# A change to a kernel

A Trainium2 kernel in raw Bass. Each change is traced through the code before it is run; then its result is given, and at the end why.

## The inputs

From the reference program:

~~~python
D_MODEL = 1024
BATCH = 1
SEQ = 256
DEPTH = 1
A_HEADS = 8
A_HEAD_DIM = 64
A_WIDTH = A_HEADS * A_HEAD_DIM
DILATED_PATTERNS = ((128, 1), (512, 4), (2048, 16))
BAND_BLOCK = 128
B_HEADS = 4
QK_NOPE_DIM = 128
QK_ROPE_DIM = 64
QK_HEAD_DIM = QK_NOPE_DIM + QK_ROPE_DIM
V_HEAD_DIM = 128
Q_LORA_RANK = 256
KV_LORA_RANK = 256
B_WIDTH = B_HEADS * V_HEAD_DIM
ROPE_THETA = 10000.0
Q_BLOCK = 128
MIX_WIDTH = A_WIDTH + B_WIDTH
IN_PROJ_WIDTH = 3 * A_WIDTH + Q_LORA_RANK + KV_LORA_RANK + QK_ROPE_DIM
NUM_BUCKETS = 32
MAX_DISTANCE = 2048
N_EXPERTS = 32
TOP_K = 4
D_FF = D_MODEL
SWIGLU_LIMIT = 7.0
SWIGLU_ALPHA = 1.702
EXPERT_BLOCK = 256
RMS_EPS = 1e-6
kernel_name = 'hybrid_dilated_mla_moe_block'
_drawn_inputs = setup_inputs
def setup_inputs(seed: int = 0) -> dict:
    key = jax.random.key(seed)
    ks = jax.random.split(key, 20)
    f32 = jnp.float32
    def nrm(k, shape, scale):
        return jax.random.normal(k, shape, f32) * scale
    def gain(k, shape):
        return 1.0 + 0.02 * jax.random.normal(k, shape, f32)
    L = DEPTH
    return {
        'x': nrm(ks[0], (BATCH, SEQ, D_MODEL), 1.0),
        'attn_norm_g': gain(ks[1], (L, D_MODEL)),
        'w_in': nrm(ks[2], (L, D_MODEL, IN_PROJ_WIDTH), D_MODEL ** -0.5),
        'a_q_norm_g': gain(ks[3], (L, A_HEAD_DIM)),
        'a_k_norm_g': gain(ks[4], (L, A_HEAD_DIM)),
        'rel_bias': nrm(ks[5], (NUM_BUCKETS, A_HEADS), 0.5),
        'q_a_norm_g': gain(ks[6], (L, Q_LORA_RANK)),
        'w_q_b': nrm(ks[7], (L, Q_LORA_RANK, B_HEADS * QK_HEAD_DIM), Q_LORA_RANK ** -0.5),
        'kv_a_norm_g': gain(ks[8], (L, KV_LORA_RANK)),
        'w_kv_b': nrm(ks[9], (L, KV_LORA_RANK, B_HEADS * (QK_NOPE_DIM + V_HEAD_DIM)), KV_LORA_RANK ** -0.5),
        'b_q_norm_g': gain(ks[10], (L, QK_HEAD_DIM)),
        'b_k_norm_g': gain(ks[11], (L, QK_HEAD_DIM)),
        'w_out': nrm(ks[12], (L, MIX_WIDTH, D_MODEL), MIX_WIDTH ** -0.5),
        'ffn_norm_g': gain(ks[13], (L, D_MODEL)),
        'router_w': nrm(ks[14], (L, D_MODEL, N_EXPERTS), D_MODEL ** -0.5),
        'router_b': nrm(ks[15], (L, N_EXPERTS), 0.01),
        'w_gate_up': nrm(ks[16], (L, N_EXPERTS, D_MODEL, 2 * D_FF), D_MODEL ** -0.5),
        'b_gate_up': nrm(ks[17], (L, N_EXPERTS, 2 * D_FF), 0.02),
        'w_down': nrm(ks[18], (L, N_EXPERTS, D_FF, D_MODEL), D_FF ** -0.5),
        'b_down': nrm(ks[19], (L, N_EXPERTS, D_MODEL), 0.02),
    }
def setup_inputs(seed=0):
    import zlib
    import numpy as np
    out = dict(_drawn_inputs(seed))
    spreads = {}
    factors = {'attn_norm_g': 3.108,
     'a_q_norm_g': 2.935,
     'a_k_norm_g': 6.662,
     'q_a_norm_g': 4.427,
     'b_q_norm_g': 3.984,
     'b_k_norm_g': 4.424,
     'b_gate_up': 5.194,
     'b_down': 21.341,
     'kv_a_norm_g': 3.209,
     'ffn_norm_g': 2.863,
     'router_b': 10.185}
    for name, (base, spread) in spreads.items():
        noise = np.random.default_rng([zlib.crc32(name.encode()), seed]).standard_normal(out[name].shape)
        drawn = base * np.exp(spread * noise) if base else spread * noise
        out[name] = jnp.asarray(drawn.astype(out[name].dtype))
    for name, factor in factors.items():
        out[name] = (out[name] * factor).astype(out[name].dtype)
    return out
~~~

## The kernel

This version passes the check below. Parts that the changes do not touch are left out, as marked.

~~~python
from contextlib import ExitStack
import numpy as np
import concourse.bass as bass
from concourse import mybir
F32 = mybir.dt.float32
BF16 = mybir.dt.bfloat16
I32 = mybir.dt.int32
ALU = mybir.AluOpType
ACT = mybir.ActivationFunctionType
AX = mybir.AxisListType.X
P = 128
SEQ, D = 256, 1024
TT = SEQ // P
KD = D // P
# ... lines 15 to 22 left out
EXPERTS, TOP_K, FF = 32, 4, 1024
# ... lines 24 to 29 left out
MAX_MORE = 16
MORE = MAX_MORE + 2
# ... lines 32 to 34 left out
NCHUNK, DCHUNK = 4, 2
# ... lines 36 to 38 left out
    before = np.triu(np.ones((P, P), np.float32), 1)
# ... lines 40 to 61 left out
class Steps:
    def __init__(self, sem, names):
        self.sem, self.names, self.next = sem, list(names), 0
# ... lines 65 to 67 left out
    def done(self, name, instruction):
        assert self.names[self.next] == name, (self.names[self.next], name)
        self.next += 1
        instruction.then_inc(self.sem, 1)
# ... lines 72 to 99 left out
        "b_gate_up": v["b_gate_up"][0].reshape(EXPERTS, 2, P, 2, 4).transpose(1, 3, 0, 2, 4).reshape(P, HALF),
        "w_down": v["w_down"][0],
        "b_down": v["b_down"][0],
    }
def layer_kernel(nc, x, x_t, vectors, rope_gains, w_ck_rows, w_q_rows, w_v_rows, rel_bias, w_q_b, w_kv_b, w_out0, w_out1, router_w,
                 w_gate_up, b_gate_up, w_down, b_down, c_all, c_count, out):
    with ExitStack() as ctx:
        def sb(name, shape, dt=F32):
            return ctx.enter_context(nc.sbuf_tensor(name, shape, dt))
        def sem(name):
            return ctx.enter_context(nc.semaphore(name))
        ring = sb("ring", [P, 2 * KD * 2 * FF])
        dring = sb("dring", [P, 2 * KD * D])
        GU = [ring[:, b * KD * 2 * FF:(b + 1) * KD * 2 * FF].rearrange("p (k n) -> p k n", k=KD) for b in range(2)]
        DN = [dring[:, b * KD * D:(b + 1) * KD * D].rearrange("p (k n) -> p k n", k=KD) for b in range(2)]
        late = dring[:, KD * D:]
        xs = late[:, 4096:6144].rearrange("p (t n) -> p t n", t=TT)
        hn = sb("hn", [P, TT, D])
        work = sb("work", [P, 4352])
        ident = sb("ident", [P, P])[:, :]
        iota = sb("iota", [P, 64])[:, :]
        eye3 = sb("eye3", [P, EXPERTS])[:, :]
        b_gu = sb("b_gu", [P, HALF])[:, :]
        st = sb("st", [P, 128])
        rt = sb("rt", [P, 192])
        vecs = sb("vecs", [P, 64])
        gains, ffn_gain_pk, router_bias = vecs[:, 0:24], vecs[:, 24:32], vecs[:, 32:64]
# ... lines 127 to 133 stand in the diff
            w0 += n
            return work[:, w0 - n:w0]
        GT, y_flat, xe_flat, sel_flat, selG_flat, hT, gu_flat = (wcut(n) for n in (256, 1024, 1024, 256, 256, 512, 1024))
        assert w0 == 4352
        y_sb = y_flat.rearrange("p (h n) -> p h n", h=2)
        xeT = xe_flat.rearrange("p (k j) -> p k j", k=KD)
        sel = sel_flat.rearrange("p (t j) -> p t j", t=TT)
        selG = selG_flat.rearrange("p (t j) -> p t j", t=TT)
        y_end = [y_sb[:, n, :] for n in range(2)]
        GT_end = [GT, sel_flat]
        g_sb, u_sb = gu_flat[:, 0:512], gu_flat[:, 512:1024]
        sqw = work[:, 0:1280]
        zeros = y_flat[:, 0:HALF]
        rope_flat = work[:, 2304:2816]
        rs0 = rope_flat[:, 0:256].rearrange("p (h r) -> p h r", h=B_HEADS)
        rs1 = rope_flat[:, 256:512].rearrange("p (h r) -> p h r", h=B_HEADS)
        hT_last = xe_flat[:, 0:512]
        w_router = hT[:, 0:256].rearrange("p (k e) -> p k e", k=KD)
        k_rot = hT[:, 256:384].rearrange("p (t r) -> p t r", t=TT)
        rope_g = hT[:, 384:512]
        part_logits = [hT[:, 256 + t * P:256 + (t + 1) * P] for t in range(TT)]
        gq_rope, gk_rope = hT[:, 384:448], hT[:, 448:512]
        causal = gu_flat[:, 0:256]
        cos2 = gu_flat[:, 256:384].rearrange("p (t r) -> p t r", t=TT)
        sin2 = gu_flat[:, 384:512].rearrange("p (t r) -> p t r", t=TT)
        before, ones = gu_flat[:, 640:768], gu_flat[:, 768:896]
        row_id, expert_id = gu_flat[:, 896:897], gu_flat[:, 897:897 + EXPERTS]
# ... lines 161 to 171 left out
        T = ring[:, KD * 2 * FF:]
# ... lines 173 to 190 left out
        counts = T[:, 512:512 + SEQ]
# ... lines 192 to 234 left out
        R = gu_flat
# ... lines 236 to 244 left out
        table = R[:, 480:480 + 3 * MORE]
        pairs = R[:, 560:561]
# ... lines 247 to 280 left out
        pe_steps, dve_steps, act_steps, pool_steps = sem("pe_steps"), sem("dve_steps"), sem("act_steps"), sem("pool_steps")
        def first_home(k):
            ps, at = ((ps_gate, 0), (ps_a, 0), (ps_b, 0), (ps_a, 2))[k // 2]
            return ps, (at + k % 2) * PAIR
        PE = Steps(pe_steps, list(first_done) + [n for n, _, _ in jobs[:-len(tail)] if n not in first_done] + list(tail_done) + ["cnt", "cum", "gateT", "table"])
        ACTS = Steps(act_steps,
                     ["sqx0", "sqx1"]
                     + [f"{n}{t}" for t in range(2) for n in ("pC", "pE", "pK", "sqc", "sqc_b", "sqe")]
                     + [f"{n}0" for n in ("qba", "qbb", "kva", "kvb", "sqq", "sqk", "pQ", "sqa")]
                     + [f"{n}1" for n in ("qba", "qbb", "kva", "kvb", "sqq", "sqk", "pQ", "sqa")]
                     + ["pV0"]
                     + [f"{n}{t}" for t in range(2) for n in ("tnk", "trq", "trk", "tak")]
                     + [f"e0{h}" for h in range(12)] + [f"e1{h}" for h in range(8)] + ["P00", "P01", "P02"]
                     + [f"e1{h}" for h in range(8, 12)] + ["pV1", "vA0", "P10", "P12", "P14", "vA1"]
                     + ["sq2_00", "sq2_10", "sq2_01", "hn0", "lgp0", "exp0", "sq2_11", "sq2_11r", "lgp1", "hn1a", "hn1", "exp1"])
        DVE = Steps(dve_steps,
                    ["busy"] + [f"xg{k}" for k in range(KD)] + ["rx0", "rx1", "ga", "gb", "rc0", "cT0", "rc1", "cT1"]
                    + [f"{n}{t}" for t in range(2) for n in ("sumq", "rq", "sumk", "addk", "rk", "sumA", "rAq", "rAk", "nscale", "kpe", "kscale")]
                    + [f"{n}{t}" for t in range(2) for n in ("tnq", "taq")]
                    + [f"s0h{h}" for h in range(0, 4)] + ["max00"] + [f"s0h{h}" for h in range(4, 8)] + ["max01"]
                    + [f"s0h{h}" for h in range(8, 12)] + ["max02"]
                    + [f"s1h{h}" for h in range(0, 4)] + ["max10", "rden0"] + [f"s1h{h}" for h in range(4, 8)] + ["max11", "rden10"]
                    + [f"s1h{h}" for h in range(8, 12)] + ["max12", "rden11", "n12", "n13", "vB0", "rden12", "n14", "n15"]
                    + ["P11", "P13", "P15", "vB1"]
                    + ["low", "low4", "first0"]
                    + ["oP00", "y_seed00", "oP10", "hT00", "y_seed10", "oP01", "hT10", "r20", "hT01", "y_seed01", "oP11", "lg0"]
                    + [f"{n}0" for n in ("max8_", "top", "rep", "mask", "nm1_")]
                    + ["oP11r", "hT11", "r2e", "hT11r", "r21", "posr0", "sel00", "lg1"]
                    + [f"{n}1" for n in ("max8_", "top", "rep", "mask", "nm1_")]
# ... lines 310 to 316 stand in the diff
                     + [f"{n}{t}" for t in range(2) for n in ("pc", "gk", "kc", "ks1", "ks2", "kadd")]
                     + [f"{n}{t}" for t in range(2) for n in ("gq", "qc", "qs1", "qs2", "qadd", "pq", "pk", "pa")]
                     + ["n00", "n01", "n02", "n10", "n11", "zero_G", "p20", "p21", "zero_y"])
        ld = {n: sem("ld_" + n) for n in ("xt0", "xt1", "xt4", "x0", "x1", "vecs", "rope_g", "ident", "const", "late", "wCE0", "wCK0", "wCK1", "wCK2", "wCK3", "wCK4",
                                          "wCK6", "wQ", "wV", "lora", "bias", "router", "wout0", "wout1", "b_gu", "b_dn")}
        st_out = sem("st_out")
        gu_loaded = [[sem(f"gu_loaded{b}{c}") for c in range(NCHUNK)] for b in range(2)]
        dn_loaded = [sem(f"dn_loaded{b}") for b in range(2)]
        gu_last = [[sem(f"gu_last{b}{c}") for c in range(NCHUNK)] for b in range(2)]
        gu_used, dn_used = sem("gu_used"), sem("dn_used")
        select_steps, sel_ready, onehot_ready = sem("select_steps"), sem("sel_ready"), sem("onehot_ready")
        xet_done, xet_ready = sem("xet_done"), sem("xet_ready")
        xet_first_done, xet_first_ready = sem("xet_first_done"), sem("xet_first_ready")
        gu_begun, gu_first, gu_half = sem("gu_begun"), sem("gu_first"), sem("gu_half")
        gt_done, gt_ready, gt_right = sem("gt_done"), sem("gt_ready"), sem("gt_right")
        gate_ready, up_ready, upgate_ready = sem("gate_ready"), sem("up_ready"), sem("upgate_ready")
        sig_ready, h_ready = sem("sig_ready"), sem("h_ready")
        t_done, hT_ready = sem("t_done"), sem("hT_ready")
        y_ready, y_final, out_ready = sem("y_ready"), sem("y_final"), sem("out_ready")
        dn_last, y_left, y_right, out_dve = sem("dn_last"), sem("y_left"), sem("y_right"), sem("out_dve")
        LAST_DOWN = tuple((0, r, 2) for r in range(0, KD, 2)) + ((1, 0, 2), (1, 2, 2)) + tuple((1, r, 1) for r in range(4, KD))
        dn_last_loaded = [sem(f"dn_last_loaded{n}") for n in range(len(LAST_DOWN))]
        SEL_OPS = 4
        def fill(t, c, n=1):
            return t[:, c * (KD // NCHUNK):(c + n) * (KD // NCHUNK), :]
        def gu_dram(e, c, n=1):
            w = w_gate_up[e] if isinstance(e, int) else w_gate_up[bass.ds(e, 1)].rearrange("a d f -> (a d) f")
            return w.rearrange("(p k) f -> p k f", k=KD)[:, c * (KD // NCHUNK):(c + n) * (KD // NCHUNK), :]
        def dn_whole(e):
            w = w_down[e] if isinstance(e, int) else w_down[bass.ds(e, 1)].rearrange("a d f -> (a d) f")
            return w.rearrange("(p k) f -> p k f", p=P)
        def dn_dram(e, c):
            return dn_whole(e)[:, c * (KD // DCHUNK):(c + 1) * (KD // DCHUNK), :]
        def dn_fill(b, c):
            return DN[b][:, c * (KD // DCHUNK):(c + 1) * (KD // DCHUNK), :]
        SLABS = ((0, 1), (1, 1), (2, 1), (3, 1), (4, 2), (6, 2))
        block = ctx.enter_context(nc.Block())
        @block.sync
        def _(sp):
# ... lines 356 to 399 left out
            def first_down(b, c, k0, n):
                sp.dma_start(dn_fill(b, c)[:, k0:k0 + n, :], dn_dram(b, c)[:, k0:k0 + n, :]).then_inc(dn_loaded[b], 16)
# ... lines 402 to 422 left out
            def expert(slot):
                if isinstance(slot, int):
                    return slot
                return sp.value_load(slot_e[0:1, bass.ds(slot, 1)], min_val=0, max_val=EXPERTS - 1)
            def fetch_first():
                e = [expert(b + 2) for b in range(2)]
                sp.wait_ge(gu_begun, 1)
                sp.dma_start(GU[0][:, 0, 0:FF], gu_dram(e[0], 0)[:, 0, 0:FF]).then_inc(gu_half, 16)
                for c in range(NCHUNK):
                    sp.wait_ge(gu_first, c + 1)
                    f0 = 0 if c else FF
                    sp.dma_start(fill(GU[0], c)[:, 0, f0:], gu_dram(e[0], c)[:, 0, f0:]).then_inc(gu_half, 16)
                    sp.wait_ge(gu_used, c + 1)
                    sp.dma_start(fill(GU[0], c)[:, 1:2, :], gu_dram(e[0], c)[:, 1:2, :]).then_inc(gu_loaded[0][c - c % 2], 16)
                for c in range(NCHUNK):
                    sp.wait_ge(gu_used, NCHUNK + c + 1)
                    sp.dma_start(fill(GU[1], c), gu_dram(e[1], c)).then_inc(gu_loaded[1][c - c % 2], 16)
                for n in range(2 * DCHUNK):
                    b, c = n // DCHUNK, n % DCHUNK
                    sp.wait_ge(dn_used, n + 1)
                    sp.dma_start(dn_fill(b, c), dn_dram(e[b], c)).then_inc(dn_loaded[b], 16)
            def fetch_second():
                for c in range(NCHUNK):
                    sp.wait_ge(gu_used, 2 * NCHUNK + c + 1)
                    sp.dma_start(fill(GU[0], c), gu_dram(4, c)).then_inc(gu_loaded[0][c - c % 2], 16)
                for c in range(0, NCHUNK, 2):
                    sp.wait_ge(gu_used, 3 * NCHUNK + c + 2)
                    sp.dma_start(fill(GU[1], c, 2), gu_dram(5, c, 2)).then_inc(gu_loaded[1][c], 16)
                sp.wait_ge(dn_used, 3 * DCHUNK)
                sp.dma_start(DN[0], dn_whole(4)).then_inc(dn_loaded[0], 16)
# ... lines 453 to 467 stand in the diff
                    for c in range(NCHUNK):
                        sp.wait_ge(gu_used, i * (2 * NCHUNK) + (b * NCHUNK + c + 1))
                        sp.dma_start(fill(GU[b], c), gu_dram(e[b], c)).then_inc(gu_last[b][c], 16)
                for n, (b, r, rows) in enumerate(LAST_DOWN):
                    c, k = r // 4, r % 4
                    if k == 0:
                        sp.wait_ge(dn_used, i * (2 * DCHUNK) + b * DCHUNK + c + 1)
                    sp.dma_start(dn_fill(b, c)[:, k:k + rows, :], dn_dram(e[b], c)[:, k:k + rows, :]).then_inc(dn_last_loaded[n], 16)
            fetch_first()
            sp.wait_ge(dve_steps, DVE.at("turns_less"))
# ... lines 478 to 485 stand in the diff
                    sp.wait_ge(out_dve if h == 0 else out_ready, t + 1)
                    half = slice(h * HALF, (h + 1) * HALF)
                    sp.dma_start(out[0, t * P:(t + 1) * P, half], y_out[:, t, half]).then_inc(st_out, 16)
            sp.wait_ge(st_out, 16 * 2 * TT)
        @block.tensor
        def _(pe):
            def begin(name):
                n = job_at[name]
                last_here = [m for m in range(n) if bank_at[m] == bank_at[n]][-1:]
                for m in last_here:
                    _, engine, step = jobs[m]
                    if engine == "dve":
                        pe.wait_ge(dve_steps, DVE.at(step))
                    else:
                        pe.wait_ge(act_steps, ACTS.at(step))
                return bank_of(name)
            def keep_busy(columns):
                nc.tensor.matmul(bank[7][:, 0:columns], zeros[:, 0:P], zeros[:, 0:columns], start=True, stop=True)
            pe.wait_ge(dve_steps, DVE.at("busy"))
            keep_busy(HALF)
            keep_busy(3 * P)
            def project(name, t, w, n):
                b = begin(name)
                for k in range(KD):
                    last = nc.tensor.matmul(b[:, 0:n], xT[:, k, t * P:(t + 1) * P], w[:, k, :], start=k == 0, stop=k == KD - 1)
                PE.done(name, last)
# ... lines 512 to 752 left out
                        last = half_row(b, k, u)
                return last
            def gate_up_piece(b, c):
                gate_up_rows(b, range(c * KD // NCHUNK, (c + 1) * KD // NCHUNK)).then_inc(gu_used, 1)
            def gate_up(i, b, pieces):
                for c in pieces:
                    if c % 2 == 0:
                        pe.wait_ge(gu_loaded[b][c], 48 if isinstance(i, int) else (i + (3 - b)) * 16)
                    pe.wait_ge(xet_ready, i * 2 + (1 if c < NCHUNK // 2 else 2))
                    gate_up_piece(b, c)
            def gate_up_first(b, pieces):
                for c in pieces:
                    pe.wait_ge(gu_loaded[b][c], 16)
                    gate_up_piece(b, c)
            def gate_up_last(i, b, pieces):
                for c in pieces:
                    pe.wait_ge(gu_last[b][c], 16)
                    pe.wait_ge(xet_ready, i * 2 + (1 if c < NCHUNK // 2 else 2))
                    gate_up_piece(b, c)
            def turn_hidden(n):
                pe.wait_ge(h_ready, n + 1)
                for c in range(4):
                    last = nc.tensor.transpose(ps_gate[:, c * P:(c + 1) * P], g_sb[:, c * P:(c + 1) * P], ident)
                last.then_inc(t_done, 1)
            def place_rows(i):
                pe.wait_ge(sel_ready, i * 2 + 1)
                pe.wait_ge(up_ready, i * 2 + 2)
# ... lines 780 to 787 stand in the diff
                            last = nc.tensor.matmul(down_of[b][64 * h:64 * h + 64, :], hT[:, o:o + SLOT], DN[b][:, c * 4 + k, h * HALF:(h + 1) * HALF],
                                                    start=c == 0 and k == 0, stop=c == DCHUNK - 1 and k == 3)
# ... lines 790 to 797 stand in the diff
                gather(range(0, 4)).then_inc(xet_done, 1)
                gather(range(4, KD)).then_inc(xet_done, 1)
# ... lines 800 to 807 stand in the diff
                        pe.wait_ge(gu_loaded[0][k // 2], 16)
                    gate_up_rows(0, range(k, k + 1)).then_inc(used, 1)
                pe.wait_ge(gu_loaded[0][0], 16)
                pe.wait_ge(xet_first_ready, 1)
                for u, used in ((0, gu_begun), (1, gu_first)):
                    half_row(0, 0, u).then_inc(used, 1)
                first_row(1, gu_used)
                pe.wait_ge(xet_first_ready, 2)
                first_row(2, gu_first)
                gather_first(range(4, 6), 1).then_inc(xet_done, 1)
                first_row(3, gu_used)
                pe.wait_ge(xet_ready, 1)
                first_row(4, gu_first)
                gather_first(range(6, KD), 1).then_inc(xet_done, 1)
                nc.tensor.matmul(cnt_ps, mask[:, 0, :], ones[:, 0:1], start=True, stop=False)
                PE.done("cnt", nc.tensor.matmul(cnt_ps, mask[:, 1, :], ones[:, 0:1], start=False, stop=True))
                first_row(5, gu_used)
                pe.wait_ge(dve_steps, DVE.at("x3"))
                PE.done("cum", nc.tensor.matmul(cum_ps, before[0:EXPERTS, 0:EXPERTS], extra[0:EXPERTS, :], start=True, stop=True))
                pe.wait_ge(xet_ready, 2)
                first_row(6, gu_first)
                pe.wait_ge(onehot_ready, 1)
                add_bias(0)
                pe.wait_ge(dve_steps, DVE.at("gate1"))
                for t in range(TT):
                    last = nc.tensor.transpose(gate_ps[:, t * P:(t + 1) * P], gate[:, t, :], ident)
                PE.done("gateT", last)
                pe.wait_ge(dve_steps, DVE.at("tE"))
                PE.done("table", nc.tensor.matmul(table_ps, ones[0:EXPERTS, :], table_in, start=True, stop=True))
                first_row(7, gu_used)
                pe.wait_ge(dve_steps, DVE.at("table"))
                pe.wait_ge(y_ready, 1)
                gate_up_first(1, range(0, 2))
                pe.wait_ge(onehot_ready, 2)
                add_bias(1)
                turn_hidden(0)
                gate_up_first(1, range(2, 4))
                pe.wait_ge(ld["b_dn"], 16)
# ... lines 846 to 852 stand in the diff
                gate_up(i, 0, range(2, 4))
                pe.wait_ge(y_ready, i * 2 + 1)
                scatter()
                gate_up(i, 1, range(0, 2))
                pe.wait_ge(onehot_ready, i * 2 + 2)
                add_bias(1)
# ... lines 859 to 865 stand in the diff
            def last_pair(i):
                gate_up_last(i, 0, range(0, 2))
                pe.wait_ge(onehot_ready, i * 2 + 1)
                add_bias(0)
                gate_up_last(i, 0, range(2, 4))
                pe.wait_ge(y_ready, i * 2 + 1)
                scatter()
                gate_up_last(i, 1, range(0, 2))
                pe.wait_ge(onehot_ready, i * 2 + 2)
                add_bias(1)
                turn_hidden(i * 2)
                gate_up_last(i, 1, range(2, 4))
                pe.wait_ge(hT_ready, i * 2 + 1)
                down_last(0, range(0, 6), ps_up, hT)
                turn_hidden(i * 2 + 1)
                place_rows(i)
                down_last(0, range(6, 8), ps_up, hT)
                pe.wait_ge(gt_ready, i + 1)
                pe.wait_ge(gt_right, 1)
                pe.wait_ge(hT_ready, i * 2 + 2)
                down_last(1, range(0, 4), ps_b, hT_last)
                for t in range(TT):
                    scatter_end(0, t, 0, HALF, 1)
                down_last(1, range(4, 8), ps_b, hT_last)
                for t in range(TT):
                    for q in range(2):
                        last = scatter_end(1, t, q * 256, (q + 1) * 256, 2 + q)
                    last.then_inc(y_final, 1)
            def scatter_end(n, t, c0, c1, copied):
                for h in range(2):
                    half, cols = slice(64 * h, 64 * h + 64), slice(c0, c1)
                    pe.wait_ge((y_left, y_right)[h], copied)
                    last = nc.tensor.matmul(y_acc[t][h][:, cols], GT_end[n][half, t * P:(t + 1) * P], y_end[n][half, cols],
                                            start=False, stop=n == 1, skip_group_check=True)
                return last
            def down_last(b, rows, ps, h_sb):
                for r in rows:
                    c, k = r // 4, r % 4
                    for n, (piece_b, piece_r, _) in enumerate(LAST_DOWN):
                        if (piece_b, piece_r) == (b, r):
                            pe.wait_ge(dn_last_loaded[n], 16)
                    o = k * P + c * SLOT
                    for h in range(2):
                        last = nc.tensor.matmul(ps[64 * h:64 * h + 64, :], h_sb[:, o:o + SLOT], DN[b][:, r, h * HALF:(h + 1) * HALF],
                                                start=r == 0, stop=r == KD - 1)
                if rows[-1] == KD - 1:
                    last.then_inc(dn_last, 1)
            first_pair()
# ... lines 914 to 922 stand in the diff
            def own(name):
                act.wait_ge(act_steps, ACTS.at(name))
            def square_x(t):
                act.wait_ge(ld[f"x{t}"], 16)
                ACTS.done(f"sqx{t}", nc.scalar.activation(sq[:, 0:D], xs[:, t, :], ACT.Square, scale=float(D) ** -0.5, accum_out=r_x[:, t:t + 1]))
                own(f"sqx{t}")
            def scaled(name, o, n, r):
                act.wait_ge(pe_steps, PE.at(name))
                ACTS.done(name, nc.scalar.activation(o, bank_of(name)[:, 0:n], ACT.Copy, scale=r))
            def first_parts(t):
                act.wait_ge(pool_steps, POOL.at(f"px{t}"))
                scaled(f"pC{t}", pr[:, t, C_COL:C_COL + CE_HALF], CE_HALF, r_x[:, t:t + 1])
                scaled(f"pE{t}", pr[:, t, C_COL + CE_HALF:IN_W], CE_HALF, r_x[:, t:t + 1])
                scaled(f"pK{t}", pr[:, t, 512:1024], 512, r_x[:, t:t + 1])
            def square_latent(t):
                own(f"pE{t}")
                for g, n in ((0, "sqc"), (1, "sqc_b")):
                    ACTS.done(f"{n}{t}", nc.scalar.activation(sq[:, 0:LORA], pr[:, t, C_COL + g * LORA:C_COL + (g + 1) * LORA], ACT.Square,
                                                              scale=float(LORA) ** -0.5, accum_out=r_c[:, t, g:g + 1]))
                    own(f"{n}{t}")
                ACTS.done(f"sqe{t}", nc.scalar.activation(sq[:, 0:ROPE], pr[:, t, KPE_COL:IN_W], ACT.Square, accum_out=s_kpe[:, t:t + 1]))
                own(f"sqe{t}")
            square_x(0)
            act.dma_start(rope_g, rope_gains[:, :]).then_inc(ld["rope_g"], 16)
            act.dma_start(counts, c_count[:, :]).then_inc(ld["bias"], 16)
            act.dma_start(bias_a, rel_bias.rearrange("p (h t) -> p h t", h=A_HEADS)).then_inc(ld["bias"], 16)
# ... lines 949 to 1000 left out
            def square(t, g, part=None):
                name = f"{t}{g}r" if part else f"{t}{g}"
                act.wait_ge(dve_steps, DVE.at(f"oP{name}"))
                cols = slice(g * HALF, (g + 1) * HALF) if part is None else slice(g * HALF + part * 256, g * HALF + (part + 1) * 256)
                at = g + (part or 0)
                ACTS.done(f"sq2_{name}", nc.scalar.activation(hn[:, t, cols], xs[:, t, cols], ACT.Square, scale=float(D) ** -0.5,
# ... lines 1007 to 1045 left out
            def expert_rows(b, n):
                act.wait_ge(dn_used, (n + 1) * DCHUNK)
# ... lines 1048 to 1050 left out
            def pair_of_experts(i):
                sigmoid(0, i * 2)
                turned_hidden(i * 2, hT)
                sigmoid(1, i * 2 + 1)
                rows_placed(i)
                expert_rows(0, i * 2)
                turned_hidden(i * 2 + 1, hT)
                expert_rows(1, i * 2 + 1)
# ... lines 1059 to 1075 left out
            pair_of_experts(0)
            act.wait_ge(dve_steps, DVE.at("turns_less"))
            turns_less = act.value_load(turns[0:1, 0:1], min_val=EXPERTS // 2 - 1, max_val=(EXPERTS + MAX_MORE) // 2 - 1)
            with act.Fori(1, turns_less) as i:
                pair_of_experts(i)
            last_pair(turns_less)
        @block.vector
        def _(dve):
# ... lines 1084 to 1089 left out
            def mean(name, r, add, times):
                DVE.done(name, V.tensor_scalar(r, r, add, times, ALU.add, ALU.mult))
# ... lines 1092 to 1117 left out
            for t in range(TT):
                dve.wait_ge(act_steps, ACTS.at(f"sqk{t}"))
                DVE.done(f"sumq{t}", V.tensor_reduce(r_q[:, t, :], sqw[:, 0:768].rearrange("p (h n) -> p h n", h=4), AX, ALU.add))
                own(f"sumq{t}")
                mean(f"rq{t}", r_q[:, t, :], QK_DIM * EPS, 1.0)
                DVE.done(f"sumk{t}", V.tensor_reduce(r_k[:, t, :], sqw[:, 768:1280].rearrange("p (h n) -> p h n", h=4), AX, ALU.add))
                own(f"sumk{t}")
                DVE.done(f"addk{t}", V.tensor_scalar(r_k[:, t, :], r_k[:, t, :], s_kpe[:, t:t + 1], 1.0 / QK_DIM, ALU.add, ALU.mult))
# ... lines 1126 to 1128 left out
                DVE.done(f"sumA{t}", V.tensor_reduce(r_a[:, t, :], sq[:, 0:1024].rearrange("p (h n) -> p h n", h=16), AX, ALU.add))
# ... lines 1130 to 1148 left out
            def masked(t, m):
                nk = (t + 1) * P
                for h in range(4 * m, 4 * m + 4):
                    n, j = place_of[t, h]
                    r = r_a[:, t, h:h + 1] if h < 8 else r_q[:, t, h - 8:h - 7]
                    add = bias_a[:, h, SEQ - nk:SEQ] if h < 8 else causal[:, SEQ - nk:SEQ]
                    DVE.done(f"s{t}h{h}", V.scalar_tensor_tensor(prob[t][:, h, :], ps(n)[:, j * nk:(j + 1) * nk], r, add, ALU.mult, ALU.add))
# ... lines 1156 to 1184 left out
            def residual(t, g):
                part = xs[:, t, g * HALF:(g + 1) * HALF]
                DVE.done(f"oP{t}{g}", V.tensor_tensor(part, ps(f"oP{t}{g}"), part, ALU.add))
# ... lines 1188 to 1190 left out
            def residual_end(n):
                name, at = ("oP11r", 768) if n else ("oP11", HALF)
                part = xs[:, 1, at:D]
                DVE.done(name, V.tensor_tensor(part, ps(name)[:, 0:D - at], part, ALU.add))
            def mean2(t):
                dve.wait_ge(act_steps, ACTS.at(f"sq2_{t}1"))
                if t == 0:
                    DVE.done("r20", V.tensor_scalar(r_2[:, 0:1], ss_2[:, 0, 0:1], ss_2[:, 0, 1:2], EPS, ALU.add, ALU.add))
                else:
                    DVE.done("r2e", V.tensor_scalar(ss_early, ss_2[:, 1, 0:1], ss_2[:, 1, 1:2], EPS, ALU.add, ALU.add))
            def mean2_end():
                dve.wait_ge(act_steps, ACTS.at("sq2_11r"))
                own("r2e")
                DVE.done("r21", V.tensor_tensor(r_2[:, 1:2], ss_2[:, 1, 2:3], ss_early, ALU.add))
# ... lines 1205 to 1209 left out
            def logits(t):
                src = ps(f"lg{t}")
                dve.wait_ge(pool_steps, POOL.at(f"p2{t}"))
                DVE.done(f"lg{t}", V.scalar_tensor_tensor(lg[:, t, 0:EXPERTS], src[:, 0:EXPERTS], r_2[:, t:t + 1], router_bias[:, :],
                                                          ALU.mult, ALU.add))
# ... lines 1215 to 1229 left out
            def place(t):
                src = ps(f"rank{t}")
                own(f"mask{t}")
                DVE.done(f"posr{t}", V.scalar_tensor_tensor(pos[:, t, :], src[:, 0:EXPERTS], 1.0, mask[:, t, :], ALU.add, ALU.mult))
# ... lines 1234 to 1282 left out
            DVE.done("x1", V.tensor_scalar(extra[0:E], cnt[0:E], float(SLOT), None, ALU.is_gt))
            own("x1")
            DVE.done("x2", V.scalar_tensor_tensor(extra[0:E], cnt[0:E], 2.0 * SLOT, extra[0:E], ALU.is_gt, ALU.add))
            own("x2")
            DVE.done("x3", V.scalar_tensor_tensor(extra[0:E], cnt[0:E], 3.0 * SLOT, extra[0:E], ALU.is_gt, ALU.add))
            for t in range(TT):
                dve.wait_ge(act_steps, ACTS.at(f"exp{t}"))
                DVE.done(f"gm{t}", V.tensor_tensor(ex[:, t, :], ex[:, t, :], mask[:, t, :], ALU.mult))
                own(f"gm{t}")
                DVE.done(f"gden{t}", V.tensor_reduce(g_den[:, t:t + 1], ex[:, t, :], AX, ALU.add))
                own(f"gden{t}")
                DVE.done(f"grd{t}", V.reciprocal(g_den[:, t:t + 1], g_den[:, t:t + 1]))
                own(f"grd{t}")
                DVE.done(f"gate{t}", V.tensor_scalar(gate[:, t, :], ex[:, t, :], g_den[:, t:t + 1], None, ALU.mult))
            dve.wait_ge(pe_steps, PE.at("cum"))
            DVE.done("cum", V.tensor_copy(cum[0:E], ps_b[0:E, 8:9]))
            own("cum")
            DVE.done("td", V.tensor_scalar(tdist, iota[0:E, 0:MORE], cum[0:E], 1.0, ALU.subtract, ALU.subtract))
            own("td")
            DVE.done("tge", V.tensor_scalar(tlow, tdist, 0.0, None, ALU.is_ge))
            DVE.done("tlt", V.tensor_scalar(table_in[:, 0:MORE], tdist, extra[0:E], None, ALU.is_lt))
            own("tlt")
            DVE.done("tA", V.tensor_tensor(table_in[:, 0:MORE], table_in[:, 0:MORE], tlow, ALU.mult))
            own("tA")
            DVE.done("tR", V.scalar_tensor_tensor(table_in[:, MORE:2 * MORE], tdist, 1.0, table_in[:, 0:MORE], ALU.add, ALU.mult))
            DVE.done("tE", V.tensor_scalar(table_in[:, 2 * MORE:3 * MORE], table_in[:, 0:MORE], row_id[0:E], None, ALU.mult))
            for t in range(TT):
                for b in range(2):
                    last = V.tensor_scalar(selG[:, t, b * SLOT:(b + 1) * SLOT], iota, pos[:, t, b:b + 1], gate[:, t, b:b + 1],
                                           ALU.is_equal, ALU.mult)
            last.then_inc(sel_ready, 1)
            dve.wait_ge(pe_steps, PE.at("table"))
            DVE.done("table", V.tensor_copy(table, ps_b[:, 64:64 + 3 * MORE]))
            own("table")
# ... lines 1317 to 1322 stand in the diff
            DVE.done("first_m", V.tensor_scalar(slot_first[:, EXPERTS:SLOTS], table[:, 0:MORE], -8.0 * SLOT, 8.0 * SLOT, ALU.mult, ALU.add))
            own("first_m")
            DVE.done("first", V.scalar_tensor_tensor(slot_first[:, EXPERTS:SLOTS], table[:, MORE:2 * MORE], float(SLOT), slot_first[:, EXPERTS:SLOTS], ALU.mult, ALU.add))
            def select():
                for t in range(TT):
                    for b in range(2):
                        last = V.tensor_scalar(sel[:, t, b * SLOT:(b + 1) * SLOT], iota, rel_pos[b][:, t:t + 1], None, ALU.is_equal)
                last.then_inc(sel_ready, 1)
                for t in range(TT):
                    for b in range(2):
                        last = V.tensor_scalar(selG[:, t, b * SLOT:(b + 1) * SLOT], iota, rel_pos[b][:, t:t + 1], slot_gate[b][:, t:t + 1],
                                               ALU.is_equal, ALU.mult)
                last.then_inc(sel_ready, 1)
            def hidden(b, n):
                dve.wait_ge(gu_used, (n + 1) * NCHUNK)
                V.tensor_scalar(g_sb, gate_of[b][:, :], LIMIT, None, ALU.min).then_inc(gate_ready, 1)
                V.tensor_scalar(u_sb, up_of[b][:, :], LIMIT, -LIMIT, ALU.min, ALU.max).then_inc(up_ready, 1)
                dve.wait_ge(gate_ready, n + 1)
                dve.wait_ge(up_ready, n + 1)
                V.scalar_tensor_tensor(u_sb, u_sb, 1.0, g_sb, ALU.add, ALU.mult).then_inc(upgate_ready, 1)
                dve.wait_ge(upgate_ready, n + 1)
                dve.wait_ge(sig_ready, n + 1)
                V.tensor_tensor(g_sb.rearrange("p (c q) -> p c q", c=4), gate_of[b][:, :].rearrange("p (q c) -> p c q", c=4),
                                u_sb.rearrange("p (q c) -> p c q", c=4), ALU.mult).then_inc(h_ready, 1)
            def pair_of_experts(i):
                for b in range(2):
                    hidden(b, i * 2 + b)
                dve.wait_ge(select_steps, (i + 1) * SEL_OPS)
                dve.wait_ge(gt_done, i + 1)
                select()
                for m in take_tokens():
                    dve.wait_ge(xet_done, (i + 1) * 2 + m)
            own("first")
            pair_of_experts(0)
            turns_less = dve.value_load(turns[0:1, 0:1], min_val=EXPERTS // 2 - 1, max_val=(EXPERTS + MAX_MORE) // 2 - 1)
            with dve.Fori(1, turns_less) as i:
                pair_of_experts(i)
            for b in range(2):
                hidden(b, turns_less * 2 + b)
            dve.wait_ge(gt_done, turns_less + 1)
# ... lines 1363 to 1374 left out
        def _(pool):
# ... lines 1376 to 1378 left out
            def rotate(kind, t, o, scratch, cos, sin):
# ... lines 1380 to 1383 left out
                return G.tensor_tensor(o, scratch[0], scratch[1], ALU.add)
# ... lines 1385 to 1392 left out
            POOL.done("bias", G.tensor_tensor(bias_a, bias_a, counts.unsqueeze(1).to_broadcast([P, A_HEADS, SEQ]), ALU.add))
# ... lines 1394 to 1432 left out
            def slot_expert(n):
                if isinstance(n, int):
                    return n
                return pool.value_load(slot_e[0:1, bass.ds(n, 1)], min_val=0, max_val=EXPERTS - 1)
# ... lines 1437 to 1442 left out
            def pair_of_experts(i):
                for b in range(2):
                    select(b, i * 2 + (b + 2))
                for b in range(2):
                    e = slot_expert(i * 2 + (b + 2))
                    pool.wait_ge(gu_used, i * (2 * NCHUNK) + (b + 1) * NCHUNK)
                    G.tensor_copy(onehot[:, b, :], eye3[:, bass.ds(e, 1)].to_broadcast([P, SLOT])).then_inc(onehot_ready, 1)
            pool.wait_ge(dve_steps, DVE.at("first"))
            pair_of_experts(0)
            turns_less = pool.value_load(turns[0:1, 0:1], min_val=EXPERTS // 2 - 1, max_val=(EXPERTS + MAX_MORE) // 2 - 1)
            with pool.Fori(1, turns_less) as i:
                pool.wait_ge(sel_ready, i * 2 + 1)
                pair_of_experts(i)
# ... lines 1456 to 1474 left out
~~~

## The check

Each version is built for the chip and then run in the instruction-level simulator with its race detector on. The run must end, and the outputs must be finite and agree with the reference within bounds. A version can fail by a data race, a semaphore race, a deadlock, NaN or inf, wrong values, a read of memory that it has not written, or a refusal by the build. The simulator fills memory that was never written with NaN and refuses most reads of bytes that still belong to an earlier tile.

## Change 1, to the kernel above

~~~diff
--- before.py
+++ after.py
@@ -127,7 +127,7 @@
         onehot = sb("onehot", [P, 2, SLOT])
         minus_half = sb("minus_half", [P, 1])
         slot_e = sb("slot_e", [1, SLOTS], I32)
-        turns = sb("turns", [1, 2], I32)
+        turns = sb("turns", [1, 4], I32)
         w0 = 0
         def wcut(n):
             nonlocal w0
@@ -310,7 +310,7 @@
                     + ["posr1", "sel01", "y_seed11", "cnt", "x1", "x2", "x3"]
                     + [f"{n}{t}" for t in range(2) for n in ("gm", "gden", "grd", "gate")]
                     + ["cum", "td", "tge", "tlt", "tA", "tR", "tE"]
-                    + ["table", "pairsum", "turns_fetch", "turns_less",
+                    + ["table", "pairsum", "turns_fetch", "turns_plain", "turns_less",
                        "slots_e", "main_e", "first_m", "first"])
         POOL = Steps(pool_steps,
                      ["half", "px0", "px1", "bias"]
@@ -453,15 +453,21 @@
                 for c in range(DCHUNK):
                     sp.wait_ge(dn_used, 3 * DCHUNK + c + 1)
                     sp.dma_start(dn_fill(1, c), dn_dram(5, c)).then_inc(dn_loaded[1], 16)
-            def fetch(i):
+            def fetch(i, down_pieces=1):
                 e = [expert(i * 2 + (b + 2)) for b in range(2)]
                 for b in range(2):
                     for c in range(0, NCHUNK, 2):
                         sp.wait_ge(gu_used, i * (2 * NCHUNK) + (b * NCHUNK + c + 2))
                         sp.dma_start(fill(GU[b], c, 2), gu_dram(e[b], c, 2)).then_inc(gu_loaded[b][c], 16)
-                for b in range(2):
-                    sp.wait_ge(dn_used, i * (2 * DCHUNK) + (b + 1) * DCHUNK)
-                    sp.dma_start(DN[b], dn_whole(e[b])).then_inc(dn_loaded[b], 16)
+                if down_pieces == 1:
+                    sp.wait_ge(dn_used, i * (2 * DCHUNK) + DCHUNK)
+                    sp.dma_start(DN[0], dn_whole(e[0])).then_inc(dn_loaded[0], 16)
+                else:
+                    for c in range(DCHUNK):
+                        sp.wait_ge(dn_used, i * (2 * DCHUNK) + (c + 1))
+                        sp.dma_start(dn_fill(0, c), dn_dram(e[0], c)).then_inc(dn_loaded[0], 16)
+                sp.wait_ge(dn_used, i * (2 * DCHUNK) + 2 * DCHUNK)
+                sp.dma_start(DN[1], dn_whole(e[1])).then_inc(dn_loaded[1], 16)
             def fetch_last(i):
                 e = [expert(i * 2 + (b + 2)) for b in range(2)]
                 for b in range(2):
@@ -478,8 +484,10 @@
             turns_fetch = sp.value_load(turns[0:1, 1:2], min_val=EXPERTS // 2 - 2, max_val=(EXPERTS + MAX_MORE) // 2 - 2)
             sp.wait_ge(dve_steps, DVE.at("main_e"))
             fetch_second()
-            with sp.Fori(2, turns_fetch) as i:
+            turns_plain = sp.value_load(turns[0:1, 2:3], min_val=EXPERTS // 2 - 3, max_val=(EXPERTS + MAX_MORE) // 2 - 3)
+            with sp.Fori(2, turns_plain) as i:
                 fetch(i)
+            fetch(turns_plain, DCHUNK)
             fetch_last(turns_fetch)
             for t in range(TT):
                 for h in range(2):
@@ -780,8 +788,10 @@
                 for t in range(TT):
                     last = nc.tensor.transpose(ps_b[:, t * P:(t + 1) * P], selG[:, t, :], ident)
                 last.then_inc(gt_done, 1)
-            def down(b):
+            def down(b, counts):
                 for c in range(DCHUNK):
+                    if c < len(counts):
+                        pe.wait_ge(dn_loaded[b], counts[c])
                     for k in range(4):
                         o = k * P + c * SLOT
                         for h in range(2):
@@ -790,8 +800,7 @@
                     last.then_inc(dn_used, 1)
             def down_both(i, dn_counts):
                 pe.wait_ge(hT_ready, i * 2 + 1)
-                pe.wait_ge(dn_loaded[0], dn_counts[0])
-                down(0)
+                down(0, dn_counts[:-1])
                 turn_hidden(i * 2 + 1)
                 pe.wait_ge(gt_ready, i + 1)
                 pe.wait_ge(sel_ready, i * 2 + 2)
@@ -800,8 +809,7 @@
                 pe.wait_ge(hT_ready, i * 2 + 2)
                 pe.wait_ge(xet_ready, i * 2 + 3)
                 pe.wait_ge(y_ready, i * 2 + 2)
-                pe.wait_ge(dn_loaded[1], dn_counts[1])
-                down(1)
+                down(1, dn_counts[-1:])
             def first_pair():
                 def first_row(k, used):
                     if k % 2 == 0:
@@ -846,7 +854,7 @@
                 scatter()
                 place_rows(0)
                 down_both(0, (64, 80))
-            def pair_of_experts(i):
+            def pair_of_experts(i, dn_counts):
                 gate_up(i, 0, range(0, 2))
                 pe.wait_ge(onehot_ready, i * 2 + 1)
                 add_bias(0)
@@ -859,7 +867,7 @@
                 turn_hidden(i * 2)
                 gate_up(i, 1, range(2, 4))
                 place_rows(i)
-                down_both(i, (96, 112) if isinstance(i, int) else ((i + 5) * 16, (i + 7) * 16))
+                down_both(i, dn_counts)
             cnt_ps, cum_ps, table_ps = ps_b[0:EXPERTS, 0:1], ps_b[0:EXPERTS, 8:9], ps_b[:, 64:64 + 3 * MORE]
             gate_ps = ps_a[0:EXPERTS, 0:SEQ]
             pe.wait_ge(ld["b_gu"], 16)
@@ -914,9 +922,11 @@
             pe.wait_ge(gu_half, 16 * (NCHUNK + 1))
             pe.wait_ge(dve_steps, DVE.at("turns_less"))
             turns_less = pe.value_load(turns[0:1, 0:1], min_val=EXPERTS // 2 - 1, max_val=(EXPERTS + MAX_MORE) // 2 - 1)
-            pair_of_experts(1)
-            with pe.Fori(2, turns_less) as i:
-                pair_of_experts(i)
+            pair_of_experts(1, (96, 112))
+            turns_fetch = pe.value_load(turns[0:1, 1:2], min_val=EXPERTS // 2 - 2, max_val=(EXPERTS + MAX_MORE) // 2 - 2)
+            with pe.Fori(2, turns_fetch) as i:
+                pair_of_experts(i, ((i + 5) * 16, (i + 7) * 16))
+            pair_of_experts(turns_fetch, ((turns_fetch + 5) * 16, (turns_fetch + 6) * 16, (turns_fetch + 7) * 16))
             last_pair(turns_less)
         @block.scalar
         def _(act):
@@ -1317,6 +1327,7 @@
             DVE.done("pairsum", V.tensor_reduce(pairs[0:1], table[0:1, 0:MORE].rearrange("p (s two) -> p two s", two=2)[:, 0, :], AX, ALU.add))
             own("pairsum")
             DVE.done("turns_fetch", V.tensor_scalar(turns[0:1, 1:2], pairs[0:1], float(EXPERTS // 2 - 2), None, ALU.add))
+            DVE.done("turns_plain", V.tensor_scalar(turns[0:1, 2:3], pairs[0:1], float(EXPERTS // 2 - 3), None, ALU.add))
             DVE.done("turns_less", V.tensor_scalar(turns[0:1, 0:1], pairs[0:1], float(EXPERTS // 2 - 1), None, ALU.add))
             DVE.done("slots_e", V.tensor_copy(slot_e[0:1, EXPERTS:SLOTS], table[0:1, 2 * MORE:3 * MORE]))
             DVE.done("main_e", V.tensor_copy(slot_e[0:1, 0:EXPERTS], expert_id[0:1, :]))
~~~

### Trace

1. The hunks in order:
 - `turns` grows from `[1, 2]` to `[1, 4]` int32, 8 bytes more per partition.
 - The `DVE` list gains `turns_plain` between `turns_fetch` and `turns_less`.
 - `fetch(i, down_pieces=1)`: for `DCHUNK` pieces, `DN[0]` arrives as two DMAs, both incrementing `dn_loaded[0]` by 16. `DN[1]` stays one DMA.
 - SP loads `turns_plain` from `turns[0:1, 2:3]`, loops over `2..turns_plain`, then calls `fetch(turns_plain, DCHUNK)`.
 - `down(b, counts)` waits on `dn_loaded[b]` before chunk c if `counts[c]` exists; `down_both` passes `dn_counts[:-1]` and `dn_counts[-1:]`.
 - PE `pair_of_experts(i, dn_counts)`; PE loads `turns_fetch`, loops to it, then runs one pair with three counts.
 - DVE writes `turns[0:1, 2:3]`.

2. Does the step list match the issue order? The list reads `pairsum, turns_fetch, turns_plain, turns_less`, and the vector hunk issues `DVE.done` in that order, so the assert in `done` holds. Later `DVE.at` values are all taken from the list and shift together. Closed.

3. Who writes the new `turns` bytes before they are read? `turns[0:1, 2:3]` is written by the new `tensor_scalar` from `pairs`, after `own("pairsum")`. SP reads it after `sp.wait_ge(dve_steps, DVE.at("main_e"))`, which is later in the list. PE's new read of `turns[0:1, 1:2]` follows `pe.wait_ge(dve_steps, DVE.at("turns_less"))`; `turns_fetch` precedes that. The Trainium skill page on PSUM states that the VectorE queue is strict FIFO, and each step increments on completion. The fourth word is never read. Operands are SBUF on VectorE, the same form as the neighbouring writes. Closed.

4. Trip counts. With pairs = 0: `turns_less` = 15, `turns_fetch` = 14, `turns_plain` = 13. SP runs `fetch(2)`..`fetch(12)`, then `fetch(13, 2)`, then `fetch_last(14)`. Formerly it ran `fetch(2)`..`fetch(13)`. PE runs pairs 0, 1, the loop 2..13, pair 14, then `last_pair(15)`. Formerly the loop was 2..14. Each side handles the same pairs as before. The load bounds 13..21 fit `EXPERTS // 2 - 3` and `(EXPERTS + MAX_MORE) // 2 - 3`. Closed.

5. Do the `dn_loaded[0]` totals agree? Pair 0 waits for 64. `fetch_first` adds two DMAs, giving 96 for pair 1. `fetch_second` adds one, giving 112, and pair 2 waits (2+5)*16 = 112. Each plain `fetch` adds 16: `fetch(12)` gives 272, and pair 13 waits 18*16 = 288. That looks one DMA short, so the counting needs care.

6. Correction of step 5: `fetch(i)` feeds pair i+1, so `fetch(2)` gives 128 for pair 3, and `fetch(12)` gives 112 + 11*16 = 288 for pair 13. That agrees. `fetch(13, 2)` adds 32, ending at 320. Pair 14 waits (14+5)*16 = 304 before chunk 0 and (14+6)*16 = 320 before chunk 1. For `dn_loaded[1]`: 112 at pair 1, 144 at pair 2 from the two pieces of `fetch_second`, then (i+7)*16; pair 14 waits 336, and 144 + 12*16 = 336. The totals agree.

7. Are the slots free when refilled? `fetch(13, 2)` waits `dn_used` for 13*4+1 = 53 before chunk 0 and 54 before chunk 1. `down` increments `dn_used` once per chunk on its last matmul: pairs 0..12 give 52, pair 13's first chunk gives 53. `down` reads `DN[b][:, c * 4 + k, ...]`, which is exactly `dn_fill(0, c)` rows 4c..4c+3. The `DN[1]` wait is 13*4+4 = 56, equal to the old one. The gate/up part of `fetch` is untouched. No write-after-read fault.

8. Could the order deadlock? SP reaches the `DN[0]` pieces after `gu_used` 13*8+8 = 112, which pair 13 posts before `down_both`. PE in pair 14 waits for transfers that need only pair 13's `dn_used`. `fetch_last(14)` follows and needs pair 14. No cycle appears.

9. Can the value 304 on `dn_loaded[0]` be reached in more than one way? Before the pieces the semaphore is 288, since pair 13 waited for it. SP issues piece 0 once `dn_used` is 53, and piece 1 once `dn_used` is 54. Those two increments come from consecutive `down(0)` chunks of 16 matmuls each in pair 13. SP does not wait for piece 0 to land before issuing piece 1, and nothing in `fetch` looks at `dn_loaded`. Each piece is 128 partitions by 4 rows by 1024 fp32, 2 MiB, about 5 µs at the fabric rate, so both can be in flight together.

10. PE meets its wait for 304 only in pair 14, after pair 13's remaining down work and pair 14's gate/up. Between issue and that wait there is no synchronisation separating the two transfers' increments. The Trainium skill, DMA: Bandwidth & Descriptors, states that each participating engine posts its own +1, that completion is not FIFO per issuing engine, and that with two DMAs in flight on one semaphore a wait for the first one's full count can pass on the second one's early completions. Here 304 can be composed of, for instance, 12 from piece 0 and 4 from piece 1. Then the chunk 0 matmuls would read partitions of `DN[0]` rows 0..3 that still hold the preceding expert.

11. Do the earlier waits have the same shape? Pair 0's 64, pair 1's 96, 112 and 144 are each the total of everything issued until then. For `dn_loaded[1]`, the next pieces wait for `dn_used` 7 and 8, which pair 1's `down(1)` posts only after its wait for 112 has passed. `gate_up` waits 48 on `gu_loaded[b][c]`, with the next fill held behind `gu_used`. Where the tail takes pieces separately, each has its own semaphore: `dn_last_loaded[n]` and `gu_last[b][c]`. So 304 is an intermediate value with a second DMA outstanding, unlike these; the 320 wait for chunk 1 is a total and is sound.

12. Do other waits rescue it? Between the issue and `down(0)` chunk 0, PE waits on `gu_loaded`, `xet_ready`, `onehot_ready`, `y_ready`, `hT_ready`, `h_ready`, `gt_ready`, `sel_ready`, `up_ready` and, in pair 13's `down(1)`, `dn_loaded[1]`. The `gu_loaded` transfers for pair 14 were issued before the down pieces, and their completion proves nothing about the pieces. None of these orders piece 0's last increment against piece 1's first.

13. Remaining places: `down(1, dn_counts[-1:])` passes one count and waits before chunk 0 only, as before. For (64, 80) and (96, 112), `[:-1]` gives one count. Growth in SBUF is 8 bytes, and no space total can be formed from the printed lines. These close.

14. Weighing: indices, totals, slot reuse and `turns` hold. The one fault is the partial-count wait on `dn_loaded[0]` in the pair `turns_fetch`, which two outstanding DMAs can satisfy in different mixtures. It is present by structure on every run, whatever the values turn out to be, and a detector of semaphore races should report it; a stale read is only its possible consequence. Forecast: a semaphore race.

Verdict before the run: it fails with a semaphore race (chance of passing: 7 in 100).

### Result

The version failed with a semaphore race.

~~~text
SemaphoreRace: PE (I-1717) waits for semaphore $139 dn_loaded0 >= 304, which can be met by SP (I-347) (incremented it to 304) and also by SP (I-355) (incremented it to 320): on hardware the wait may pass after either.
~~~

## Trying a fix

Steps 9 to 12 found this fault: SP issues both `DN[0]` pieces on `dn_loaded0` without a wait between their transfers. PE's 304 is piece 0's total, while 320 belongs to piece 1 (I-355), so the repair gives the second piece its own semaphore.

~~~diff
--- before.py
+++ after.py
@@ -323,4 +323,5 @@
         gu_loaded = [[sem(f"gu_loaded{b}{c}") for c in range(NCHUNK)] for b in range(2)]
         dn_loaded = [sem(f"dn_loaded{b}") for b in range(2)]
+        dn_second = sem("dn_second")
         gu_last = [[sem(f"gu_last{b}{c}") for c in range(NCHUNK)] for b in range(2)]
         gu_used, dn_used = sem("gu_used"), sem("dn_used")
@@ -466,5 +467,5 @@
                     for c in range(DCHUNK):
                         sp.wait_ge(dn_used, i * (2 * DCHUNK) + (c + 1))
-                        sp.dma_start(dn_fill(0, c), dn_dram(e[0], c)).then_inc(dn_loaded[0], 16)
+                        sp.dma_start(dn_fill(0, c), dn_dram(e[0], c)).then_inc(dn_second if c else dn_loaded[0], 16)
                 sp.wait_ge(dn_used, i * (2 * DCHUNK) + 2 * DCHUNK)
                 sp.dma_start(DN[1], dn_whole(e[1])).then_inc(dn_loaded[1], 16)
@@ -792,5 +793,5 @@
                 for c in range(DCHUNK):
                     if c < len(counts):
-                        pe.wait_ge(dn_loaded[b], counts[c])
+                        pe.wait_ge(dn_second if c else dn_loaded[b], counts[c])
                     for k in range(4):
                         o = k * P + c * SLOT
@@ -927,5 +928,5 @@
             with pe.Fori(2, turns_fetch) as i:
                 pair_of_experts(i, ((i + 5) * 16, (i + 7) * 16))
-            pair_of_experts(turns_fetch, ((turns_fetch + 5) * 16, (turns_fetch + 6) * 16, (turns_fetch + 7) * 16))
+            pair_of_experts(turns_fetch, ((turns_fetch + 5) * 16, 16, (turns_fetch + 7) * 16))
             last_pair(turns_less)
         @block.scalar
~~~

Piece 0 alone raises `dn_loaded[0]` from 288 to 304, and piece 1 alone raises `dn_second` to 16, so each wait now has one source. `fetch_last` refills each chunk only after `dn_used` shows that its guarded read ended. The new risks are one more semaphore, with no total printable from these lines, and a fault elsewhere in the tail that the race hid. Both look small, so a pass is expected. Chance of passing: 92 in 100.

The patched version passed the check.

The patched version passed, and no second fault showed. The run does not show how far the transfers overlap, and it was not made on a chip. The patch cures the fault: each piece has its own count, and the patch adds no wait. The words "without a wait between their transfers" above are too broad: `sp.wait_ge(dn_used, ...)` stands between the two `dma_start` calls, but it orders piece 1 after PE's read of the old rows, not after piece 0's landing. The split load and its per-chunk waits stay, so nothing of the change is given up beyond one more semaphore. The printed lines show no other place to mend.

## Why change 1 failed

The DMA page of the Trainium skill decides it: engines post their +1s independently, so an intermediate count does not say which transfer landed. Before the change each `fetch` issued one whole `DN[0]` transfer, and the next, where there was one, waited for `dn_used`, posted after PE's own wait. By that page the fault could show on a chip too: chunk 0 could multiply rows of the previous expert, depending on timing (not run).

The trace in hindsight. The forecast was right. Steps 9 to 11 decided it. Step 5, "`fetch(12)` gives 272", is false: 112 + 11*16 = 288; step 6 corrects it. Step 9, "16 matmuls each", is false: four k by two h is 8 per chunk; the finding stands. Step 11, "`gate_up` waits 48", holds only for pair 1; loop pairs wait `(i + (3 - b)) * 16`. Its claim that 64 is a total rests on left-out lines, since the calls of `first_down` are not printed. The 144 that step 11 lists after pair 1's counts is pair 2's, as step 6 has it. The patched version's pass agrees with step 14 that this was the one fault.

To carry over. When DMAs that share a semaphore are waited for separately, as the pieces of a split load are, check whether the later one's increments are ordered after the earlier one's full count or after the wait for that count. If they are ordered after neither, the partial count does not identify the earlier transfer.
